# A change to a kernel

A Trainium2 kernel in Tile for eight cores. Each change is traced through the code before it is run; then its result is given, and at the end why.

## The inputs

From the reference program:

~~~python
D_MODEL = 2048
BATCH = 1
SEQ = 512
DEPTH = 1
MEM_LEN = 256
HEAD_DIM = 64
A_WIDTH = 3 * D_MODEL // 8
A_HEADS = A_WIDTH // HEAD_DIM
A_PATTERNS = ((128, 1), (512, 4), (2048, 16))
B_WIDTH = D_MODEL // 4
B_HEADS = B_WIDTH // HEAD_DIM
BLOCK_Q = 128
C_HEADS = 4
C_VW = 3 * D_MODEL // 8
C_DV = C_VW // C_HEADS
C_DK = C_DV // 2
C_KW = C_HEADS * C_DK
C_GATE_RANK = 16
C_GATE_TAU = 16.0
C_CHUNK = 64
MIX_WIDTH = A_WIDTH + B_WIDTH + C_VW
PROJ_SPLITS = (A_WIDTH, A_WIDTH, A_WIDTH, B_WIDTH, B_WIDTH, B_WIDTH, B_HEADS, C_KW, C_KW, C_VW, C_VW, C_GATE_RANK)
PROJ_WIDTH = sum(PROJ_SPLITS)
CROSS_HEADS = 4
CROSS_DH = 128
CROSS_WIDTH = CROSS_HEADS * CROSS_DH
D_FF = ((8 * D_MODEL // 3 + 127) // 128) * 128
CONV_W = 3
REL_BUCKETS = 32
REL_MAX_DIST = 2048
EPS = 1e-6
kernel_name = 'hybrid_dilated_fox_gla_block'
_drawn_inputs = setup_float32
def setup_float32(seed: int = 0) -> dict:
    key = jax.random.key(0)
    ks = jax.random.split(key, 21)
    def nrm(k, shape, scale):
        return jax.random.normal(k, shape, jnp.float32) * scale
    def gain(k, shape):
        return 1.0 + 0.05 * jax.random.normal(k, shape, jnp.float32)
    return {
        'x': nrm(ks[0], (BATCH, SEQ, D_MODEL), 1.0),
        'mem': nrm(ks[1], (BATCH, MEM_LEN, D_MODEL), 1.0),
        'rel_table': nrm(ks[2], (REL_BUCKETS, A_HEADS), 0.5),
        'mem_norm': gain(ks[3], (D_MODEL,)),
        'norm_final': gain(ks[4], (D_MODEL,)),
        'norm_mix': gain(ks[5], (DEPTH, D_MODEL)),
        'w_in': nrm(ks[6], (DEPTH, D_MODEL, PROJ_WIDTH), D_MODEL ** -0.5),
        'f_bias': 3.0 + nrm(ks[7], (DEPTH, B_HEADS), 0.1),
        'c_gate_w2': nrm(ks[8], (DEPTH, C_GATE_RANK, C_KW), C_GATE_RANK ** -0.5),
        'c_gate_b': nrm(ks[9], (DEPTH, C_KW), 0.1),
        'c_norm': gain(ks[10], (DEPTH, C_DV)),
        'w_out': nrm(ks[11], (DEPTH, MIX_WIDTH, D_MODEL), MIX_WIDTH ** -0.5),
        'norm_cross': gain(ks[12], (DEPTH, D_MODEL)),
        'w_cq': nrm(ks[13], (DEPTH, D_MODEL, CROSS_WIDTH), D_MODEL ** -0.5),
        'w_ckv': nrm(ks[14], (DEPTH, D_MODEL, 2 * CROSS_WIDTH), D_MODEL ** -0.5),
        'w_co': nrm(ks[15], (DEPTH, CROSS_WIDTH, D_MODEL), CROSS_WIDTH ** -0.5),
        'norm_ffn': gain(ks[16], (DEPTH, D_MODEL)),
        'w_up': nrm(ks[17], (DEPTH, D_MODEL, 2 * D_FF), D_MODEL ** -0.5),
        'conv_w': nrm(ks[18], (DEPTH, CONV_W, D_FF), CONV_W ** -0.5),
        'conv_b': nrm(ks[19], (DEPTH, D_FF), 0.02),
        'w_down': nrm(ks[20], (DEPTH, D_FF, D_MODEL), D_FF ** -0.5),
    }
def setup_float32(seed=0):
    import zlib
    import numpy as np
    out = dict(_drawn_inputs(seed))
    spreads = {}
    factors = {'mem_norm': 7.73,
     'f_bias': 54.48,
     'c_gate_b': 3.45,
     'c_norm': 2.95,
     'norm_cross': 8.0,
     'conv_b': 36.901,
     'norm_ffn': 8.0}
    for name, (base, spread) in spreads.items():
        noise = np.random.default_rng([zlib.crc32(name.encode()), seed]).standard_normal(out[name].shape)
        drawn = base * np.exp(spread * noise) if base else spread * noise
        out[name] = __import__('jax').numpy.asarray(drawn.astype(out[name].dtype))
    for name, factor in factors.items():
        out[name] = (out[name] * factor).astype(out[name].dtype)
    return out
def setup_inputs():
    return {k: jnp.asarray(v).astype(jnp.bfloat16) for k, v in setup_float32(0).items()}
~~~

## The kernel

This version passes the check below. Parts that the changes do not touch are left out, as marked.

~~~python
import math
import numpy as np
import ml_dtypes
import concourse.bass as bass
from concourse import mybir
G = 2
S, D, KT = 512, 2048, 16
R = S // G
NB = R // 128
NCH = R // 64
RO = R // 8
EPS = 1e-6
# ... lines 13 to 16 left out
BF = mybir.dt.bfloat16
HF = mybir.dt.float16
F32 = mybir.dt.float32
# ... lines 20 to 30 left out
def _bucket(dist):
    d = np.maximum(dist, 1).astype(np.float32)
    large = 16 + (np.log(d / 16) / math.log(2048 / 16) * 16).astype(np.int32)
    return np.where(dist < 16, dist, np.minimum(large, 31)).astype(np.int32)
def _bias_tables():
    t = np.zeros((3, 34, 640), np.float32)
    t[:, 32] = NEG
    for n, top in enumerate((511, 383, 511)):
        for u in range(639):
            d = top - u
            if 0 <= d < S:
                c = int(d <= 128) + int(d % 4 == 0) + int(d % 16 == 0)
                if c:
                    t[n, _bucket(np.array([d]))[0], u] = 1.0
                    hi = np.float32(ml_dtypes.bfloat16(math.log(c)))
# ... lines 46 to 48 left out
class Plan:
    HOP = 0.12
    def __init__(self):
        self.free = {}
        self.flags = {}
        self.slots = {}
        self.ready = 0.0
        self.last = None
        self.queue = []
        self.dma = 0.0
        self.bias = 0.0
    def issue(self, engine, cost, latency=0.0):
        start = max(self.free.get(engine, 0.0), self.ready + (self.HOP if self.last != engine else 0.0))
# ... lines 62 to 69 stand in the diff
            self.dma = max(self.dma, at) + cost
            if f:
                self.flags[f] = self.dma + 2.0
            if f and f == flag:
                break
    def eta(self, flag):
        if flag in self.flags:
            return self.flags[flag]
        t = self.dma
        for at, cost, f in self.queue:
            t = max(t, at) + cost
            if f == flag:
                return t + 2.0
        return None
    def send(self, cost):
        t = self.ready + 0.8
        self.drain(t + 1.0)
        self.dma = max(self.dma, t) + cost
        return self.dma + 1.5
    def add(self, flag, at=None):
        self.flags[flag] = self.ready if at is None else at
    def spawn(self, gen):
        self.threads.append([self.ready, self.last, gen, None, 0.0])
    def run(self, *gens):
        self.threads = threads = [[0.0, None, *(g if isinstance(g, tuple) else (0.0, g))] for g in gens]
        threads[:] = [[t, e, g, None, bias] for t, e, bias, g in threads]
        while threads:
            best = key = None
            for t in threads:
                blocked, at = t[3], t[0]
                if blocked is not None:
                    if isinstance(blocked, str):
                        if not self.slots[blocked]:
                            continue
                    else:
                        etas = [self.eta(f) for f in blocked]
                        if None in etas:
                            continue
                        at = max(at, *etas)
                now = self.free.get("PE", 0.0)
                k = ((max(at, now) if t[4] > 0 else at + t[4]), t[4]) if at <= now else (at, t[4])
                if best is None or k < key:
                    best, key = t, k
            assert best is not None, [t[3] for t in threads]
            if isinstance(best[3], tuple):
                for f in best[3]:
                    if f not in self.flags:
                        self.drain(0.0, f)
                best[0] = max([best[0]] + [self.flags[f] for f in best[3]])
            self.ready, self.last, best[3] = best[0], best[1], None
            try:
                r = next(best[2])
            except StopIteration:
                threads.remove(best)
                continue
            best[0], best[1] = self.ready, self.last
            if isinstance(r, float):
                best[0] = max(best[0], r)
            elif r is not None:
                best[3] = r
class Engine:
    def __init__(self, real, name, plan):
        self._real, self._name, self._plan = real, name, plan
    def __getattr__(self, op):
# ... lines 134 to 136 left out
        def call(*a, **k):
# ... lines 138 to 143 left out
            if self._name == "PE":
                cost = max(n * 0.52e-3 * (4 if op == "matmul" and k["rhs"].dtype == F32 else 1), 0.03)
            elif self._name == "ACT":
                cost, latency = 0.1 + n * 0.84e-3, 0.12
            elif self._name == "POOL":
                cost = 0.1 + n * 1.1e-3
            else:
                src = k.get("in_", k.get("in0", a[1] if len(a) > 1 else None))
                fast = op in ("tensor_copy", "tensor_scalar") and src.space != bass.MemoryType.PSUM
                cost = 0.07 + n * (0.55e-3 if fast else 1.04e-3)
            self._plan.issue(self._name, cost, latency)
# ... lines 155 to 159 left out
def _kernel(tc, ins, outs):
    nc = tc.nc
    F = Plan()
    pool, sync = nc.gpsimd, nc.sync
    pe, dve, act = Engine(nc.tensor, "PE", F), Engine(nc.vector, "DVE", F), Engine(nc.scalar, "ACT", F)
    gp = Engine(nc.gpsimd, "POOL", F)
# ... lines 166 to 171 stand in the diff
    causal_c = nc.inline_tensor(causal.astype(bf16), name="causal_c")
    triu_c = nc.inline_tensor(np.triu(np.ones((64, 64), np.float32)), name="triu_c")
    sel_np = np.zeros((4, 64, 8), np.float32)
    for m in range(4):
        sel_np[m, :, 2 * m:2 * m + 2] = 1.0
    sel_c = nc.inline_tensor(sel_np, name="sel_c")
# ... lines 178 to 181 left out
    const_guard, cp = enter("const", "left")
    wq_guard, wqp = enter("wq", "left")
    pb_guard, pb = enter("attn", "left")
    pa_guard, p1 = enter("proj", "right")
# ... lines 186 to 188 left out
    F.slots = {t: [0.0] * n for t, n in COUNT.items()}
# ... lines 190 to 192 left out
    def slot(tag, shape, dt, name):
# ... lines 194 to 197 left out
        if t > F.ready:
            F.ready = t
# ... lines 200 to 211 left out
    def give(tag):
        F.slots[tag].append(F.ready)
    def wait(*flags):
        if not all(f in F.flags for f in flags):
            yield flags
        F.ready = max([F.ready] + [F.flags[f] for f in flags])
    def until(t):
        if t > F.ready:
            yield float(t)
# ... lines 221 to 225 left out
    def enter_exchange(stream, outs, sems):
        aps = [t[:] for t in outs]
        with tc.collective(replica_groups=GROUPS, shared_outs=aps, sems=sems, stream=stream) as cc:
            cc.wait_entry_barrier(synchronizes=aps)
        return [cc, list(cc.sems)]
    ALL, EACH = dict(repeat="R p f -> S p R f"), dict(rearrange="R p S f -> S p R f")
    def send(block, cost, *parts):
        cc, slots = block
# ... lines 234 to 238 left out
        return F.send(cost)
    def gather(block, dst, src):
        return send(block, size(dst[:]) * 2 / 0.36e6, (dst, src[:], ALL))
# ... lines 242 to 245 left out
    def copy(e, out, in_, scale=None):
        if e is act:
            act.activation(out, in_, ACTF.Copy, scale=1.0 if scale is None else scale)
        elif scale is None:
            dve.tensor_copy(out, in_)
        else:
            dve.tensor_scalar(out=out, in0=in_, scalar1=scale, scalar2=None, op0=ALU.mult)
    wT = [p1.tile([128, KT, 128], BF, name=f"wT{i}") for i in range(3)]
    wT.append(p1.tile([128, KT, 112], BF, name="wT3"))
    wT.append(p1.tile([128, KT, 97], BF, name="wT4"))
    wRc = p1.tile([128, KT, 192], BF, name="wRc")
    O_QA, O_KA, O_VA, O_QB, O_KB, O_VB, O_F = 0, 768, 1536, 2304, 2816, 3328, 3840
    O_CQ, O_CK, O_CV, O_CR, O_GL = 3848, 4232, 4616, 5384, 6152
    ident = cp.tile([128, 128], HF, name="ident")
    identb = p1.tile([128, 128], BF, name="identb")
    grows = cp.tile([32, 128], BF, name="grows")
    gcols = cp.tile([128, 4, KT], BF, name="gcols")
    gains = {n: gcols[:, i, :] for i, n in enumerate(("norm_mix", "mem_norm", "norm_cross", "norm_ffn"))}
    side_t = wqp.tile([128, 2, D], BF, tag="w_co0", bufs=1, name="side")
    side = side_t[0:96, 0, :]
    wck = side_t[:, 1, :].rearrange("p (k c) -> p k c", k=KT)
    xo = side[0:64, :]
    pid = sync.partition_id()
    apid = act.partition_id()
    pair = pid // 2
    for b in range(4):
        e, i = ((sync, pid), (act, apid))[b % 2]
        e.dma_start(out=xo[16 * b:16 * b + 16, :], in_=ins["x"][0, bass.ds(i * 16 + b * 128, 16), :])
    sync.dma_start(out=side[64:96, :], in_=ins["mem"][0, bass.ds(pid * 32, 32), :])
    act.dma_start(out=identb[:], in_=identb_c[:, :])
    act.dma_start(out=gains["norm_mix"], in_=ins["norm_mix"][0].rearrange("(p k) -> p k", k=KT))
    act.preload_act_table_set(TABLE)
    act.dma_start(out=gains["mem_norm"], in_=ins["mem_norm"].rearrange("(p k) -> p k", k=KT))
    for i, n in enumerate(("norm_cross", "norm_ffn")):
# ... lines 280 to 293 stand in the diff
    col(wT[3], 96, 16, slice(O_GL, O_GL + 16), "w3")
    col(wT[4], 0, 96, bass.ds(pair * 96 + O_CK, 96))
    qA = pb.tile([64, S], HF, name="qA")
    kA = pb.tile([128, S], HF, name="kA")
    qH = pb.tile([128, G, R // 2], HF, name="qH")
# ... lines 299 to 301 left out
    Cc = [pb.tile([97, R + 1], F32, name=f"Cc{g}") for g in range(G)]
    states = pb.tile([96, G * NCH + 1, 96], F32, name="states")
    eAB = [pb.tile([128, 8, R], HF, name=f"eAB{g}") for g in range(G)]
    eC = [pb.tile([96, 8, R], HF, name=f"eC{g}") for g in range(G)]
# ... lines 306 to 312 stand in the diff
    a2a = [cp.tile([128, 8, 2 * RO], HF, name=f"a2a{g}") for g in range(G)]
    a_outs = [t[:] for t in (*xg, xm, kvT, *ssaC, *eC, *eAB, *eH, *a2a)]
    a_block = tc.collective(replica_groups=GROUPS, shared_outs=a_outs, sems=32, stream="a")
    acc = a_block.__enter__()
    xa = [acc, list(acc.sems)]
# ... lines 318 to 320 left out
    rel = cp.tile([34, 2], BF, name="rel")
    dve.memset(rel[:], 1.0)
    oh = [pb.tile([34, 640], BF, tag=t, bufs=1, name="oh") for t in ("sg", "osb")]
    fb_b = cp.tile([128, 1], BF, name="fb_b")
    cw2 = cp.tile([16, 96], BF, name="cw2")
    cgb_b = cp.tile([96, 1], BF, name="cgb_b")
    cn_bc = cp.tile([64, 96], BF, name="cn_bc")
    cmask = pb.tile([128, 512], BF, name="cmask")
    triu = cp.tile([64, 64], F32, name="triu")
    sel = cp.tile([64, 8], F32, name="sel")
    with nc.allow_non_contiguous_dma(reason="small vectors"):
        pool.dma_start(out=rel[0:32, 0:1], in_=ins["rel_table"][:, bass.ds(ppid, 1)])
        pool.dma_start(out=rel[0:32, 1:2], in_=ins["rel_table"][:, bass.ds(ppair + 8, 1)])
        pool.dma_start(out=oh[0][:], in_=onehot_c[0, :, :])
        pool.dma_start(out=oh[1][:], in_=onehot_c[bass.ds(phalf + 1, 1), :, :].rearrange("a p r -> (a p) r"))
        pool.dma_start(out=ident[:], in_=ident_c[:, :])
        pool.dma_start(out=cw2[:], in_=ins["c_gate_w2"][0, :, bass.ds(ppair * 96, 96)])
        pool.dma_start(out=cgb_b[:], in_=ins["c_gate_b"][0, bass.ds(ppair * 96, 96)].unsqueeze(1))
        pool.dma_start(out=fb_b[:], in_=ins["f_bias"][0:1, bass.ds(ppid, 1)].to_broadcast([128, 1]))
        pool.dma_start(out=triu[:], in_=triu_c[:, :])
        pool.dma_start(out=cmask[:], in_=causal_c[:, :])
        pool.dma_start(out=cn_bc[:], in_=ins["c_norm"][0:1, bass.ds(phalf * 96, 96)].to_broadcast([64, 96]))
        pool.dma_start(out=sel[:], in_=sel_c[bass.ds(ppair, 1), :, :].rearrange("a p r -> (a p) r"))
    acc.wait_entry_barrier(synchronizes=a_outs)
    a_block.__exit__(None, None, None)
    onesb = cp.tile([128, 128], BF, name="onesb")
    dve.memset(onesb[:], 1.0)
    eps_t = cp.tile([128, 1], F32, name="eps_t")
    dve.memset(eps_t[:], EPS)
    onesf = cp.tile([128, 128], F32, name="onesf")
    dve.memset(onesf[:], 1.0)
    fb = cp.tile([128, 1], F32, name="fb")
    cgb = cp.tile([96, 1], F32, name="cgb")
    toe = [pb.tile([128, 512], F32, name=f"toe{h}") for h in range(2)]
    pidv = dve.partition_id()
    halfv = pidv % 2
    halfa = apid % 2
    w_cq = wqp.tile([128, KT, 512], BF, name="w_cq")
# ... lines 359 to 366 stand in the diff
        col(wRc, 96, 96, bass.ds(pid * 96 + O_CR, 96), "wc", after)
        col(wT[2], 0, 64, bass.ds(pid * 64 + O_QB, 64))
        col(wT[2], 64, 64, bass.ds(pid * 64 + O_KB, 64), "w2")
        for t, o in ((0, O_QA), (1, O_KA)):
            col(wT[t], 0, 64, bass.ds(pid * 64 + o, 64))
            col(wT[t], 64, 64, bass.ds(pair * 64 + (o + 512), 64), f"w{t}")
        yield from wait("toe_out")
        wRa = W["a"] = p1.tile([128, KT, 192], BF, tag="wRa", bufs=1, name="wRa")
        col(wRa, 0, 64, bass.ds(pid * 64 + O_VA, 64))
        col(wRa, 64, 64, bass.ds(pair * 64 + (O_VA + 512), 64))
        col(wRa, 128, 64, bass.ds(pid * 64 + O_VB, 64), "wa")
        bulk_load(wck, ins["w_ckv"][0].rearrange("(p k) c -> p k c", k=KT), 1.56, "wck")
        wout = ins["w_out"][0]
        bulk_load(woH[:], wout[512:768, :].rearrange("(r p) c -> p r c", p=64), 0.4)
        t = pb.tile([128, 2, 8, 256], BF, name="wo")
        bulk_load(t[0:64, 0], wout[0:512, :].rearrange("(r p) c -> p r c", p=64), 0.8)
        bulk_load(t[64:128, 0], wout[768:1280, :].rearrange("(r p) c -> p r c", p=64), 0.8)
        bulk_load(t[0:96, 1], wout[1280:2048, :].rearrange("(r p) c -> p r c", p=96), 1.2, "wo")
        wo["AB"], wo["C"] = t[:, 0], t[0:96, 1]
        yield from wait("sss0")
        for k in range(0, KT, 4):
            if k == CQ:
# ... lines 389 to 394 stand in the diff
            sync.dma_start(out=cws[20 + i:21 + i, 64:112], in_=src[bass.ds(pid * FC + 640, 48)].unsqueeze(0))
    def inv_sqrt(out, ss, n):
        act.activation(out, ss, ACTF.Ln, bias=eps_t[0:out.shape[0], :], scale=1.0 / n)
# ... lines 398 to 400 left out
    xv = [t[:].rearrange("p r (k b f) -> p k b r f", b=NB, f=16) for t in xg]
    def blocks(g):
        yield from wait(f"x{g}")
        for k in range(0, KT, 4):
            for b in range(NB):
                o = xc[g][:, k:k + 4, b, :].rearrange("p k (r f) -> p k r f", f=16)
# ... lines 407 to 412 stand in the diff
        junk2 = pb.tile([96, D // 2], BF, tag="sbuf_s", bufs=3, name="junk2")
        ss = pb.tile([96, 4], F32, name="ss")
        act.activation(junk[:], side[:, 0:D // 2], ACTF.Square, accum_out=ss[:, 0:1])
        dve.tensor_tensor_reduce(out=junk2[:], in0=side[:, D // 2:D], in1=side[:, D // 2:D], scale=1.0, scalar=0.0,
                                 op0=ALU.mult, op1=ALU.add, accum_out=ss[:, 1:2])
# ... lines 418 to 420 left out
        dve.tensor_scalar(out=dg[:, 0, :], in0=identb[0:96, 0:96], scalar1=ss[:, 3:4], scalar2=None, op0=ALU.mult)
        dve.scalar_tensor_tensor(out=dg[:, 1, :], in0=identb[0:96, 0:96], scalar=ss[:, 3:4], in1=dg[:, 0, :],
                                 op0=ALU.mult, op1=ALU.subtract)
        ps = []
        for hk in range(2):
# ... lines 426 to 429 left out
            ps.append(p)
        def out(n, halves, gain):
            t = pb.tile([128, KT, 32], HF, tag="pT", bufs=3, name="xn0")
            w = KT // len(halves)
            dst = (*xg, xm)[n]
            for i, p in enumerate(halves):
                k = slice(i * w, i * w + w)
                dve.tensor_tensor(out=t[:, k, :], in0=p, in1=gains[gain][:, k].unsqueeze(2).to_broadcast([128, w, 32]), op=ALU.mult)
                part = slice(i * w * 32, (i + 1) * w * 32)
                F.add(f"x{n}" if i + 1 == len(halves) else f"x{n}a",
                      send(xa, 2.9 / len(halves), (dst[:, :, part], t[:, k, :].rearrange("p k f -> p (k f)"), ALL)))
# ... lines 441 to 446 stand in the diff
        yield from own_rows()
        gt = yield from glp([128, 32], BF, name="gp")
# ... lines 449 to 455 left out
                pe.matmul(p[:, k, :], lhsT=sidek[:, k, :], rhs=dg[:, h, 64:96], start=(h == 0), stop=(h == 1))
        yield
# ... lines 458 to 464 stand in the diff
            for c0 in (0, 320):
                ps = yield from glp([1, 320], name="vecp")
                pe.matmul(ps[:], lhsT=rel[:, h:h + 1], rhs=oh[h][:, c0:c0 + 320], start=True, stop=True)
                dve.tensor_copy(vec[:, c0:c0 + 320], ps[:])
                give("gla")
            v = vec
            src = bass.AP(tensor=v.tensor, offset=v.offset + 127, ap=[list(v.ap[0]), [-1, 128], [1, 512]])
            pool.dma_start(out=toe[h][:], in_=src)
            yield
        F.add("toe", F.ready + 6.0)
        F.add("toe_out", 0.0)
# ... lines 476 to 487 left out
    def rproj(b, w, n):
        yield from wait(f"xc{b // NB}")
        yield from wait(f"w{w}")
        ps = yield from big([128, n], name="rp")
        for k in range(KT):
            pe.matmul(ps[:], lhsT=xc[b // NB][:, k, b % NB, :], rhs=W[w][:, k, :], start=(k == 0), stop=(k == KT - 1))
# ... lines 494 to 496 left out
    def proj_cq(g):
        st = sts[g]
        ps = yield from tproj(g, 3, 112)
        def evacuate():
# ... lines 501 to 507 left out
            F.add(f"gate{g}")
# ... lines 509 to 520 left out
    def proj_rc(b):
        g, j = divmod(b, NB)
# ... lines 523 to 563 left out
    def gates(g):
        st = sts[g]
        yield from wait(f"gate{g}", f"ck{g}", *([f"f{g - 1}"] if g else []))
        gate = yield from glp([96, R], name="gate")
# ... lines 568 to 591 left out
    def gla(g):
# ... lines 593 to 618 left out
        at = yield from glp([64, NCH, 64], name="atp")
# ... lines 620 to 634 left out
        yield from wait(*[f"rc{g * NB + j}" for j in range(NB)])
# ... lines 636 to 645 left out
        gp.tensor_tensor(out=sg[:], in0=sg[:], in1=r, op=ALU.mult)
        gp.tensor_tensor(out=sg[:], in0=sg[:], in1=cn_bc[:].unsqueeze(1).to_broadcast([64, NCH, 96]), op=ALU.mult)
# ... lines 648 to 674 left out
        sent = gather(xa, ssa, ss)
        F.add(f"sss{g}")
        gp.tensor_tensor(out=osb[:], in0=osb[:], in1=sg[:], op=ALU.mult)
# ... lines 678 to 695 left out
    def soft_attn(q, k, nk, bias, vcol, dst, last, flag, pT):
# ... lines 697 to 710 left out
        dve.tensor_scalar(out=p[:, 0:nk], in0=p[:, 0:nk], scalar1=sm[:, 1:2], scalar2=None, op0=ALU.mult)
# ... lines 712 to 721 left out
        def values():
# ... lines 723 to 729 left out
            F.add(flag)
# ... lines 731 to 733 left out
    def probs(g, n):
# ... lines 735 to 738 left out
        if not pts:
            pts.append(p1.tile([128, 5, 4, 128], HF, tag="xc0", bufs=1, name="pTs"))
# ... lines 741 to 745 left out
    def attn_b(g, j):
        b = g * NB + j
        yield from wait(f"p2{g}", f"f{g}")
        mix_tiles(g)
        nk = 128 * (b + 1)
        yield from soft_attn(qB[:, b * 128:(b + 1) * 128], kB[:, 0:nk], nk,
                             cmask[:, 384 - 128 * b:384 - 128 * b + nk], 128, mAB[g][64:128, j * 128:(j + 1) * 128], b,
                             f"ab{g}{j}", lambda: probs(g, j))
    def attn_a(g, j):
        b = g * NB + j
        yield from wait(f"p0{g}", f"p1{g}", "toe")
        mix_tiles(g)
        nk = 128 * (b + 1)
        yield from soft_attn(qA[:, b * 128:(b + 1) * 128], kA[0:64, 0:nk], nk,
                             toe[0][:, 384 - 128 * b:384 - 128 * b + nk], 0, mAB[g][0:64, j * 128:(j + 1) * 128], b,
                             f"aa{g}{j}", lambda: probs(g, 2 + j))
    def attn_h(g):
        yield from wait(f"p0{g}", f"p1{g}", "toe")
        mix_tiles(g)
        nk = 256 * (g + 1)
        yield from soft_attn(qH[64:128, g, :], kA[64:128, 0:nk], nk,
                             toe[1][:, 256 - 256 * g:256 - 256 * g + nk], 64, mH[g][:], g * NB + 1,
                             f"ah{g}", lambda: probs(g, 4))
    def chain(*gens):
# ... lines 770 to 783 stand in the diff
            if k % 4 == 3:
                yield
        F.add("kvmm")
        def evacuate():
            yield
            kvs = cp.tile([128, 256], HF, name="kvs")
            copy(pick(), kvs[:], ps[:])
            give("big")
            yield from wait("ms0", "msC0")
            F.add("kv", gather(xa, kvT, kvs))
        F.spawn(evacuate())
    xoT = cp.tile([128, KT, 64], BF, name="xoT")
    def own_rows():
        ps = yield from att([128, KT, 64], BF, name="xop")
# ... lines 798 to 813 left out
    xres = [cp.tile([128, KT, RO], F32, name=f"xres{g}") for g in range(G)]
    q4 = cp.tile([128, 4, 160], HF, name="q4")
    dve.memset(q4[:], 0.0)
    ops = {}
    def out_proj(g, part):
# ... lines 819 to 835 left out
        def evacuate():
            src = pb.tile([128, 8, 2 * RO], HF, tag="a2asrc", bufs=2, name="a2asrc")
            copy(pick(), src[:].rearrange("p s (a q) -> p a s q", q=16),
                 ps[:].rearrange("p t (b s q) -> p (t b) s q", b=NB, q=16))
            give("big")
            yield
            F.add(f"a2a{g}", exchange(xa, a2a[g], src))
        if part:
            F.spawn(evacuate())
    def residual_in(g):
        yield from wait(f"a2a{g}")
        d = a2a[g]
        dve.tensor_tensor(out=xres[g][:], in0=d[:].rearrange("p r (t f) -> p (r t) f", t=2),
                          in1=xoT[:, :, g * RO:(g + 1) * RO], op=ALU.add)
# ... lines 850 to 862 left out
    def gained(g, gain, tag, bufs=1):
# ... lines 864 to 866 left out
    def cross(g):
# ... lines 868 to 886 left out
        dve.scalar_tensor_tensor(out=q4[:, :, 0:RO], in0=qp[:], scalar=128.0 ** -0.5,
                                 in1=rb.unsqueeze(1).to_broadcast([128, 4, RO]), op0=ALU.mult, op1=ALU.mult)
# ... lines 889 to 895 left out
        st = cp.tile([128, 4], F32, tag="crst", bufs=1, name="crst")
        dve.tensor_reduce(out=st[:, 0:1], in_=sp[:], op=ALU.max, axis=AX.X, negate=True)
        yield
        p = cp.tile([128, 256], HF, tag="crp", bufs=1, name="crp")
# ... lines 900 to 903 left out
        dve.tensor_scalar(out=p[:], in0=p[:], scalar1=st[:, 2:3], scalar2=None, op0=ALU.mult)
# ... lines 905 to 909 left out
        pT = cp.tile([128, 2, 128], HF, tag="crpT", bufs=1, name="crpT")
# ... lines 911 to 913 left out
        op = yield from att([128, 4, RO], name="crop")
        for h in range(4):
            for mb in range(2):
                pe.matmul(op[:, h, :], lhsT=Vm[:, mb, h, :], rhs=pT[:, mb, h * RO:(h + 1) * RO], start=(mb == 0), stop=(mb == 1))
        yield
        oT = cp.tile([128, 4, RO], HF, tag="croT", bufs=1, name="croT")
# ... lines 920 to 923 left out
        dp_ = yield from att([128, KT, RO], name="codp")
        for c in range(KT):
            for h in range(4):
                pe.matmul(dp_[:, c, :], lhsT=w_co[h // 2][:, h % 2, c * 128:(c + 1) * 128], rhs=oT[:, h, :], start=(h == 0), stop=(h == 3))
# ... lines 928 to 934 left out
        xg = gained(g, "norm_ffn", "xn")
# ... lines 936 to 938 left out
        try:
            next(rb_gen)
        except StopIteration as e:
# ... lines 942 to 948 stand in the diff
            dve.tensor_tensor(out=t[:, k], in0=xg[:, k], in1=rb.unsqueeze(1).to_broadcast([128, w, RO]), op=ALU.mult)
            F.add((f"x2{g}a", f"x2{g}")[i], send(xb[0], 1.45, (ex[g][:, :, i * w * RO:(i + 1) * w * RO],
                                                             t[:, k].rearrange("p k f -> p (k f)"), ALL)))
        give("cross")
    def split_residual(g):
# ... lines 954 to 963 stand in the diff
        n = 5 * i + t if t < 5 else 20 + i
        return cw[:, n:n + 1]
    def taps():
        yield from wait("wcq")
        ps = yield from glp([128, 24], BF, name="cwp")
        pe.transpose(ps[:], cws[:], identb[:24, :24])
        yield
        dve.tensor_copy(cw[:], ps[:])
        give("gla")
        F.add("taps")
    def consts():
        yield from wait("sx1")
        pool.memset(qB[64:97, :], 0.0)
        pool.memset(kB[64:97, :], 0.0)
        pool.memset(qB[64:65, :], -1.0)
        pool.memset(qB[96:97, :], -1.0)
        pool.memset(Cc[0][:, 0:1], 0.0)
        pool.memset(states[:, 0, :], 0.0)
        dve.tensor_copy(fb[:], fb_b[:])
        dve.tensor_copy(cgb[:], cgb_b[:])
        yield
    ORDER = (((proj_cq, None), (proj_ck, None), (proj_rc, 0), (proj_rc, 1), 2, 0, 1, (proj_ra, 0), (proj_ra, 1)),
             ((proj_cq, None), (proj_ck, None), (proj_rc, 0), (proj_rc, 1), 2, 0, 1, (proj_ra, 0), (proj_ra, 1)))
    def project(g):
        for step in ORDER[g]:
            if step in (0, 1, 2):
                yield from proj_a(g, step)
            else:
                proj, b = step
                yield from (proj(g) if b is None else proj(g * NB + b))
        F.add(f"g{g}")
    def out(g, part):
        yield from wait(*((f"mix{g}", f"opc{g}") if part else (f"mixC{g}", "wo", *([f"op{g - 1}"] if g else []))))
        yield from out_proj(g, part)
# ... lines 998 to 1008 stand in the diff
        pe.matmul(warm[:], lhsT=onesb[:], rhs=onesb[:], start=True, stop=True)
    guards = {}
    def load_co():
        nonlocal w_co
        yield from wait("kvmm", "ms0", "msC0")
        w_co = [wqp.tile([128, 2, D], BF, tag=f"w_co{h}", bufs=1, name=f"w_co{h}") for h in range(2)]
# ... lines 1015 to 1052 stand in the diff
        halo = fp.tile([128, 6, 2], F32, name="halo")
        dve.memset(halo[:], 0.0)
        nf_bc = fp.tile([128, 256], BF, name="nf_bc")
        pool.dma_start(out=nf_bc[:], in_=ins["norm_final"][bass.ds(ppid * 256, 256)].unsqueeze(0).to_broadcast([128, 256]))
# ... lines 1057 to 1065 stand in the diff
            if k == KT // 2:
                yield from wait(f"x2{g}")
            pe.matmul(ps, lhsT=w[:, k, :], rhs=x[:, k], start=(k == 0), stop=(k == KT - 1))
            if k % 4 == 3:
                yield
    def ffn_up(g, tiles):
        x = ex[g][:].rearrange("p r (k b f) -> p k b r f", b=NB, f=16)
        for t in tiles:
            yield from wait(f"wu{t // 2}" if t < 5 else "wum")
            if t < 5:
                ps = yield from big([128, 2, R], name="up")
                c = slice(t % 2 * 128, t % 2 * 128 + 128)
                yield from up_mm(g, ps[:, 0, :], wG[t // 2][:, :, c], x)
                yield from up_mm(g, ps[:, 1, :], wV[t // 2][:, :, c], x)
                gate, val = ps[:, 0, :], ps[:, 1, :]
            else:
# ... lines 1082 to 1094 stand in the diff
            dve.tensor_copy(gs[lo:hi, 0:2], halo[lo:hi, t, :])
            act.copy(gs[lo:hi, 2:R + 2], gate)
            yield
            c1 = fp.tile([128, R], F32, tag="c1", bufs=2, name="c1")
            dve.tensor_scalar(out=c1[lo:hi, :], in0=gs[lo:hi, 0:R], scalar1=tap(0, t)[lo:hi],
                              scalar2=tap(3, t)[lo:hi], op0=ALU.mult, op1=ALU.add)
            dve.scalar_tensor_tensor(out=c1[lo:hi, :], in0=gs[lo:hi, 1:R + 1], scalar=tap(1, t)[lo:hi], in1=c1[lo:hi, :],
                                     op0=ALU.mult, op1=ALU.add)
            dve.scalar_tensor_tensor(out=c1[lo:hi, :], in0=gs[lo:hi, 2:R + 2], scalar=tap(2, t)[lo:hi], in1=c1[lo:hi, :],
                                     op0=ALU.mult, op1=ALU.add)
            dve.tensor_copy(halo[lo:hi, t, :], gs[lo:hi, R:R + 2])
            yield
            sl = fp.tile([128, R], F32, tag="sl", bufs=2, name="sl")
            dve.tensor_scalar(out=sl[lo:hi, :], in0=c1[lo:hi, :], scalar1=-40.0, scalar2=None, op0=ALU.max)
            act.activation(sl[lo:hi, :], sl[lo:hi, :], ACTF.Exp, scale=-1.0)
            act.activation(sl[lo:hi, :], sl[lo:hi, :], ACTF.Ln, bias=1.0)
            act.activation(sl[lo:hi, :], sl[lo:hi, :], ACTF.Exp, scale=-1.0)
# ... lines 1112 to 1123 stand in the diff
        yield from until(sent)
        ps = yield from glp([128, NB, 256], HF, name="slabp")
        dv = d[:].rearrange("p r (t b q) -> p t b r q", t=2, b=NB)
        dc = fp.tile([128, 2, NB, 8, 16], HF, tag="slabc", bufs=1, name="slabc")
# ... lines 1128 to 1130 left out
        for t in range(2):
            for b in range(NB):
                pe.transpose(ps[:, b, t * 128:(t + 1) * 128], dc[:, t, b].rearrange("p r q -> p (r q)"), ident[:])
        yield
        s = fp.tile([128, NB, 256], F32, name=f"slab{g}")
# ... lines 1136 to 1138 left out
        F.add(f"slab{g}")
    def ffn_down(g):
        for _ in range(NB):
# ... lines 1142 to 1156 stand in the diff
        F.add(f"down{g}")
    def tail(g, j, ps):
        z = fp.tile([128, 256], F32, tag="fz", bufs=2, name="fz")
        yf = fp.tile([128, 129], F32, tag="y", bufs=2, name="y")
        y = yf[:, 0:128].bitcast(BF)
        junk = fp.tile([128, 256], F32, tag="fjunk", bufs=2, name="fjunk")
# ... lines 1163 to 1165 left out
        dve.tensor_tensor(out=y, in0=z[:], in1=nf_bc[:], op=ALU.mult)
        yield
        ye = yes[g][j]
        yield from until(send(xcx[0], 1.5, (ye, yf[:], ALL)))
        tot = fp.tile([128, 2], F32, tag="ftot", bufs=2, name="ftot")
# ... lines 1171 to 1175 left out
        o = ye[:, :, 0:128].bitcast(BF)
        for r in range(0, 8, 4):
            dve.tensor_scalar(out=o[:, r:r + 3, :], in0=o[:, r:r + 3, :], scalar1=tot[:, 1:2], scalar2=None, op0=ALU.mult)
# ... lines 1179 to 1181 left out
    def run_tails(j):
        for g in range(G):
            yield from wait(f"down{g}{j}")
            yield from tail(g, j, dps[g][j])
    dps = [[], []]
    def residuals():
        yield from wait("x20", "dn")
# ... lines 1189 to 1195 stand in the diff
        gd.__exit__(None, None, None)
~~~

## The check

Each version is built for the chip and then run in the instruction-level simulator with its race detector on. The run must end, and the outputs must be finite and agree with the reference within bounds. A version can fail by a data race, a semaphore race, a deadlock, NaN or inf, wrong values, a read of memory that it has not written, or a refusal by the build. The simulator fills memory that was never written with NaN and refuses most reads of bytes that still belong to an earlier tile. Tile gives a tile its slot at its first write; tiles of one tag take their slots in the order in which the code first writes them, while other ready work may be reordered; a deadlock over slots is found when the kernel is built. The race detector takes semaphore waits and drains, with what follows from them, as order. Queue order serves between TensorE's matmuls and transposes, except in the row-tile case below; on another engine it does not order a compute instruction's write after an earlier compute instruction's read, whatever the distance. It also counts as data races, when nothing orders them, two engines on one PSUM bank and 32-partition quadrant, reads included; two matmuls from different row tiles of one tiling mode into one bank and quadrant; and two Pool instructions in which different Q7 cores both read or both write the same 16 partitions, the cores being counted from each operand's start partition. A wait on an engine's compute instruction covers its earlier compute instructions. Most reads of SBUF or PSUM bytes last written under another tensor's name are refused, padding included.

## Change 1, to the kernel above

~~~diff
--- before.py
+++ after.py
@@ -62,8 +62,8 @@
         self.free[engine] = start + cost
         self.ready = start + cost + latency
         self.last = engine
-    def load(self, cost, flag=None):
-        self.queue.append((self.ready, cost, flag))
+    def load(self, cost, flag=None, at=None):
+        self.queue.append((self.ready if at is None else at, cost, flag))
     def drain(self, until, flag=None):
         while self.queue and (flag or max(self.dma, self.queue[0][0]) <= until):
             at, cost, f = self.queue.pop(0)
@@ -166,6 +166,7 @@
     bf16 = ml_dtypes.bfloat16
     onehot_c = nc.inline_tensor(_bias_tables(), name="onehot_c")
     eye = np.eye(128, dtype=np.float32)
+    odd_c = nc.inline_tensor(np.repeat(np.eye(2, dtype=np.float32)[:, None], 48, 1), name="odd_c")
     ident_c = nc.inline_tensor(eye.astype(np.float16), name="ident_c")
     identb_c = nc.inline_tensor(eye.astype(bf16), name="identb_c")
     causal = np.where(np.arange(512)[None, :] <= np.arange(128)[:, None] + 384, 0.0, NEG).astype(np.float32)
@@ -280,14 +281,14 @@
         act.dma_start(out=grows[i * KT:(i + 1) * KT, :], in_=ins[n][0].rearrange("(k p) -> k p", p=128))
     F.dma = 4.4
     bulk = []
-    def bulk_load(out, in_, cost=1.56, flag=None, after=None):
+    def bulk_load(out, in_, cost=1.56, flag=None, after=None, at=None):
         i = sync.dma_start(out=out, in_=in_)
         depth = 3 if len(bulk) < 20 else 2
         for dep in ([bulk[-depth]] if len(bulk) >= depth else []) + ([after] if after is not None else []):
             tc.add_manual_dep(i.ins, dep.ins.name, mybir.DependencyInfo(
                 mybir.DependencyClass.Sync, mybir.DependencyReason.DATA), reason="bulk loads")
         bulk.append(i)
-        F.load(cost, flag)
+        F.load(cost, flag, at)
     def col(t, lo, n, src, flag=None, after=None):
         bulk_load(t[:, :, lo:lo + n], w_in[:, :, src], max(0.9, n * 1.46 / 64), flag, after)
     col(wT[3], 0, 96, bass.ds(pair * 96 + O_CQ, 96))
@@ -306,7 +307,7 @@
     eH = [pb.tile([64, 8, R // 2], HF, name=f"eH{g}") for g in range(G)]
     woH = pb.tile([64, 4, 256], BF, name="woH")
     ssaC = [pb.tile([64, 8, NCH], F32, name=f"ssaC{g}") for g in range(G)]
-    xg = [p1.tile([128, 8, KT * RO], HF, name=f"xg{g}") for g in range(G)]
+    xg = [wqp.tile([128, 8, KT * RO], HF, name=f"xg{g}") for g in range(G)]
     xc = [p1.tile([128, KT, NB, 128], HF, tag=f"xc{g}", bufs=1, name=f"xc{g}") for g in range(G)]
     xm = wqp.tile([128, 8, KT * 32], HF, tag="w_co1", bufs=1, name="xm")
     kvT = cp.tile([128, 8, 256], HF, name="kvT")
@@ -359,8 +360,8 @@
     wo, W = {}, {"c": wRc}
     CQ = 8
     def loads():
-        yield from wait("x1")
-        after = xa[0].last_trigger
+        yield from wait("sx1")
+        after = triggers[0]
         with nc.allow_non_contiguous_dma(reason="one gate column"):
             col(wT[4], 96, 1, bass.ds(pid + O_F, 1), "w4", after)
         col(wRc, 0, 96, bass.ds(pid * 96 + O_CV, 96), None, after)
@@ -389,6 +390,7 @@
                 yield from wait("ms0", "msC0")
             bulk_load(w_cq[:, k:k + 4, :], ins["w_cq"][0].rearrange("(k p) c -> p k c", p=128)[:, k:k + 4, :],
                       1.56, "wcq" if k == 12 else None)
+        sync.dma_start(out=odd[:], in_=odd_c[bass.ds(pid % 2, 1), :, :].rearrange("a p r -> (a p) r"))
         for i in range(4):
             src = ins["conv_w"][0, i] if i < 3 else ins["conv_b"][0]
             sync.dma_start(out=cws[5 * i:5 * i + 5, :], in_=src[bass.ds(pid * FC, 640)].rearrange("(t p) -> t p", p=128))
@@ -407,6 +409,7 @@
                 gp.tensor_copy(o, xv[g][:, k:k + 4, b])
             yield
         F.add(f"xc{g}")
+    triggers = []
     def prep():
         yield from until(6.4)
         junk = pb.tile([96, D // 2], BF, tag="sbuf_s", bufs=3, name="junk")
@@ -441,6 +444,7 @@
         for n in range(2):
             out(n, [p[:, :, n * 32:n * 32 + 32] for p in ps], "norm_mix")
             F.add(f"sx{n}")
+            triggers.append(xa[0].last_trigger)
             yield
         give("att")
         give("att")
@@ -458,7 +462,7 @@
         out(2, [p[:]], "mem_norm")
         give("att")
     def toeplitz():
-        yield from wait("x0")
+        yield from wait("gate1")
         vecs = p1.tile([1, 2, 640], F32, tag="wRa", bufs=1, name="vec")
         for h in range(2):
             vec = vecs[:, h, :]
@@ -770,14 +774,14 @@
         for g in gens:
             yield from g
     def attention(g):
-        return [chain(attn_h(g), attn_b(g, 1)), attn_a(g, 0), chain(attn_b(g, 0), attn_a(g, 1))]
+        return [chain(attn_b(g, 1), attn_b(g, 0), attn_h(g)), attn_a(g, 0), attn_a(g, 1)]
     def send_mix(g):
         yield from wait(f"ab{g}0", f"ab{g}1", f"aa{g}0", f"aa{g}1", f"ah{g}")
         F.add(f"mix{g}", send(xa, 1.9, (eAB[g], mAB[g][:], ALL), (eH[g], mH[g][:], ALL)))
         F.add(f"ms{g}")
     Vm = cp.tile([128, 2, 4, 128], HF, name="Vm")
     def memory_kv():
-        yield from wait("x2", "wck")
+        yield from wait("x2", "wck", "p21")
         ps = yield from big([128, 256], name="kvps")
         for k in range(KT):
             pe.matmul(ps[:], lhsT=wck[:, k, :], rhs=xmv[:, k], start=(k == 0), stop=(k == KT - 1))
@@ -942,7 +946,7 @@
             rb = e.value
         yield
         t = cp.tile([128, KT, RO], HF, tag="x2T", bufs=2, name="x2T")
-        yield from wait("fu")
+        yield from wait("exb")
         w = KT // 2
         for i in range(2):
             k = slice(i * w, i * w + w)
@@ -954,10 +958,11 @@
         h = fp.tile([128, 8, 2 * RO], HF, tag="x2src", bufs=2, name="x2src")
         act.copy(h[:].rearrange("p r (t f) -> p (r t) f", t=2), xres[g][:])
         return x2s[g], exchange(xcx[0], x2s[g], h)
-    ex = {}
+    ex = xg
     xb, xcx, xd, x2s = [None], [None], [None], []
     fpool = [None]
     cws = cp.tile([24, 128], BF, name="cws")
+    odd = cp.tile([48, 2], F32, name="odd")
     cw = cp.tile([128, 24], F32, name="cw")
     dve.memset(cws[:], 0.0)
     def tap(i, t):
@@ -998,11 +1003,11 @@
         F.add(f"op{g}" if part else f"opc{g}")
     def ffn():
         yield from wait("x20a")
-        yield from ffn_up(0, range(6))
+        yield from ffn_up(0, TILES[0])
         yield from wait("x21a")
-        yield from ffn_up(1, range(1))
+        yield from ffn_up(1, TILES[1][:1])
         yield from ffn_down(0)
-        yield from ffn_up(1, range(1, 6))
+        yield from ffn_up(1, TILES[1][1:])
         yield from ffn_down(1)
     warm = plain("big", [128, 128], F32, "warm")
     for _ in range(24):
@@ -1015,38 +1020,47 @@
         for k in range(4):
             bulk_load(w_co[k // 2][:, k % 2, :], ins["w_co"][0].rearrange("(k p) c -> p k c", p=128)[:, k, :],
                       1.56, "wco" if k == 3 else None)
+    def open_ffn():
+        yield from wait("g0", "g1", "xc0", "xc1")
+        xb[0] = enter_exchange("b", ex, 4)
+        F.add("exb")
     def switch_up():
         nonlocal wV, wG, wM
         yield from wait("g0", "g1", "kvmm", "taps", "ab10", "ab11", "aa10", "aa11", "ah1")
         pa_guard.__exit__(None, None, None)
         guards['fu'], fu = enter("ffu", "right", reuse_waits="tile")
-        for g in range(G):
-            ex[g] = fu.tile([128, 8, KT * RO], HF, name=f"ex{g}")
-        xb[0] = enter_exchange("b", [ex[0], ex[1]], 4)
         COLS = ((0, 256), (256, 256), (512, 128))
-        wG, wV = [], []
-        for c, n in COLS:
-            wG.append(fu.tile([128, KT, n], BF, name=f"wG{c}"))
-            wV.append(fu.tile([128, KT, n], BF, name=f"wV{c}"))
-        wM = fu.tile([128, KT, 112], BF, name="wM")
+        wG, wV = [None] * 3, [None] * 3
+        wM = None
+        order = []
+        for w, c in ((wG, 0), (wV, 0), (wG, 2), (wV, 1), (None, 0), (wG, 1), (wV, 2)):
+            order.append(c)
+            if w is None:
+                wM = fu.tile([128, KT, 112], BF, name="wM")
+            else:
+                w[c] = fu.tile([128, KT, COLS[c][1]], BF, name=f"w{len(order)}")
         w_up = ins["w_up"][0].rearrange("(k p) c -> p k c", p=128)
         dve.memset(wM[:, :, 48:64], 0.0)
         for i, (c, n) in enumerate(COLS):
             for w, o in ((wG, FF), (wV, 0)):
                 for k in range(0, KT, 8):
                     bulk_load(w[i][:, k:k + 8, :], w_up[:, k:k + 8, bass.ds(pid * FC + (o + c), n)], 1.56,
-                              f"wu{i}" if w is wV and k else None)
+                              f"wu{i}" if w is wV and k else None, at=F.flags["p11"] + 3.0 if i == 0 else None)
         bulk_load(wM[:, :, 0:48], w_up[:, :, bass.ds(pid * FC + 640, 48)], 1.1)
         bulk_load(wM[:, :, 64:112], w_up[:, :, bass.ds(pid * FC + (FF + 640), 48)], 1.1, "wum")
         F.add("fu")
     def switch_down():
-        nonlocal fp, wD, wDm, halo, nf_bc, ea
+        nonlocal fp, wD, wDm, amm, ep, halo, nf_bc, ea
         yield from wait("op0", "op1", "a2a0", "a2a1", "Vm", "wo")
         pb_guard.__exit__(None, None, None)
         guards['dn'], fp = enter("dn", "left", reuse_waits="tile")
         wD = fp.tile([128, 8, 5, 256], BF, name="wD")
-        wDm = fp.tile([48, 8, 256], BF, name="wDm")
-        ea = [fp.tile([128 if t < 5 else 48, 8, R], BF, name=f"ea{t}") for t in range(6)]
+        wDm = fp.tile([112, 4, 256], BF, name="wDm")
+        dve.memset(wDm[32:64], 0.0)
+        amm = fp.tile([112, R], BF, name="amm")
+        dve.memset(amm[32:64], 0.0)
+        ep = fp.tile([112, 4, R], BF, name="ep")
+        ea = [fp.tile([128 if t < 5 else 112, 8, R], BF, name=f"ea{t}") for t in range(6)]
         x2s.extend(fp.tile([128, 8, 2 * RO], HF, name=f"x2slab{g}") for g in range(G))
         yes.extend([fp.tile([128, 8, 129], F32, name=f"ye{g}{j}") for j in range(NB)] for g in range(G))
         xcx[0] = enter_exchange("c", [*ea, *x2s, *yes[0], *yes[1]], 12)
@@ -1057,9 +1071,10 @@
         wdn = ins["w_down"][0].rearrange("(r q) c -> r q c", q=FC)
         for r in range(8):
             bulk_load(wD[:, r, :, :], wdn[r, 0:640, :].rearrange("(t p) c -> p t c", p=128), 1.0)
-        bulk_load(wDm[:], wdn[:, 640:688, :].rearrange("r p c -> p r c"), 0.6, "wd")
+        for a in range(2):
+            bulk_load(wDm[64 * a:64 * a + 48], wdn[a:8:2, 640:688, :].rearrange("r p c -> p r c"), 0.4, "wd" if a else None)
         F.add("dn")
-    wV = wG = wM = w_co = fp = wD = wDm = halo = nf_bc = ea = None
+    wV = wG = wM = w_co = fp = wD = wDm = amm = ep = halo = nf_bc = ea = None
     yes = []
     def up_mm(g, ps, w, x):
         for k in range(KT):
@@ -1082,13 +1097,15 @@
                 ps = yield from big([112, R], name="upm")
                 yield from up_mm(g, ps[:], wM[:], x)
                 gate, val = ps[64:112, :], ps[0:48, :]
-            post[6 * g + t] = (g, t, gate, val)
+            post[g, t] = gate, val
             F.add(f"up{g}{t}")
+    TILES = ((0, 1, 2, 3, 4, 5), (0, 1, 2, 3, 5, 4))
     post = {}
     def ffn_act(half):
         for n in range(half, 12, 2):
-            yield from wait(f"up{n // 6}{n % 6}", "dn")
-            g, t, gate, val = post[n]
+            g, t = n // 6, TILES[n // 6][n % 6]
+            yield from wait(f"up{g}{t}", "dn")
+            gate, val = post[g, t]
             m, lo = (128, 0) if t < 5 else (48, 64)
             hi = lo + m
             gs = fp.tile([128, R + 2], F32, tag="gs", bufs=2, name="gs")
@@ -1112,12 +1129,23 @@
             yield
             sv = fp.tile([128, R], F32, tag="sv", bufs=2, name="sv")
             dve.tensor_tensor(out=sv[0:m, :], in0=c1[lo:hi, :], in1=sl[lo:hi, :], op=ALU.mult)
-            am = fp.tile([m, R], BF, tag=f"am{m}", bufs=2, name="am")
-            dve.tensor_tensor(out=am[:], in0=val, in1=sv[0:m, :], op=ALU.mult)
+            if t < 5:
+                am = fp.tile([128, R], BF, tag="am", bufs=2, name="am")
+                dve.tensor_tensor(out=am[:], in0=val, in1=sv[0:m, :], op=ALU.mult)
+            else:
+                am = amm
+                for a in range(2):
+                    dve.scalar_tensor_tensor(out=am[64 * a:64 * a + 48, :], in0=val, scalar=odd[0:48, a:a + 1], in1=sv[0:m, :],
+                                             op0=ALU.mult, op1=ALU.mult)
             give("big")
             if g:
                 yield from wait("down0")
-            F.add(f"ea{g}{t}", gather((xcx, xd)[g][0], ea[t], am))
+            sent = gather((xcx, xd)[g][0], ea[t], am)
+            if t == 5:
+                yield from until(sent)
+                pairs = ea[5][:].rearrange("p (m a) f -> p m a f", a=2)
+                gp.tensor_tensor(out=ep[:], in0=pairs[:, :, 0], in1=pairs[:, :, 1], op=ALU.add)
+            F.add(f"ea{g}{t}", None if t == 5 else sent)
     slab = {}
     def residual(g):
         d, sent = split_residual(g)
@@ -1142,15 +1170,17 @@
             t = yield from att([128, 256], name="down")
             dps[g].append(t)
         yield from wait("wd")
-        for t, j in [(t, j) for t in range(3) for j in range(NB)] + [(t, j) for j in range(NB) for t in range(3, 6)]:
+        order = TILES
+        T = order[g]
+        for t, j in [(t, j) for t in T[:3] for j in range(NB)] + [(t, j) for j in range(NB) for t in T[3:]]:
             yield from wait(f"ea{g}{t}")
-            for r in range(8):
-                pe.matmul(dps[g][j][:], lhsT=ea[t][:, r, j * 128:(j + 1) * 128],
+            for r in range(8 if t < 5 else 4):
+                pe.matmul(dps[g][j][:], lhsT=(ea[t] if t < 5 else ep)[:, r, j * 128:(j + 1) * 128],
                           rhs=wD[:, r, t, :] if t < 5 else wDm[:, r, :],
-                          start=(t == 0 and r == 0), stop=(t == 5 and r == 7))
+                          start=(t == 0 and r == 0), stop=(t == order[g][-1] and r == 7 - 4 * (t == 5)))
                 if r % 4 == 3:
                     yield
-            if t == 5:
+            if t == order[g][-1]:
                 F.add(f"down{g}{j}")
         if g == 0:
             xd[0] = enter_exchange("d", ea, 6)
@@ -1189,7 +1219,7 @@
         yield from residual(0)
         yield from wait("x21")
         yield from residual(1)
-    F.run(prep(), consts(), taps(), load_co(), loads(), toeplitz(), blocks(0), blocks(1), project(0), (4.0, project(1)), (2.0, memory_kv()),
+    F.run(prep(), consts(), taps(), load_co(), open_ffn(), loads(), toeplitz(), blocks(0), blocks(1), project(0), (4.0, project(1)), (2.0, memory_kv()),
           out(0, 0), out(0, 1), (5.0, out(1, 0)), out(1, 1), (6.0, ffn()), *attention(0), gla(0), send_mix(0), values_mem(), switch_up(), (-20.0, cross(0)), *attention(1), gla(1), gates(0), gates(1),
           send_mix(1), cross(1), switch_down(), ffn_act(0), ffn_act(1), residuals(), run_tails(0), run_tails(1))
     for gd in (guards["dn"], guards["fu"], psum_guard, wq_guard, const_guard):
~~~

### Trace

1. The diff, in order.
- `load` takes `at`, a number in the planner only.
- `odd_c` is a (2, 48, 2) fp32 constant in DRAM.
- `bulk_load` forwards `at`.
- `xg` moves from `p1` to `wqp`.
- `loads` waits for `sx1` and takes `triggers[0]`; it also loads `odd`.
- `prep` fills `triggers`.
- `toeplitz` waits for `gate1`.
- `attention` is regrouped, and `memory_kv` also waits for `p21`.
- `cross` waits for `exb`, and `ex = xg`.
- `open_ffn` enters stream b.
- `switch_up` allocates its weights in another order.
- `switch_down` has `wDm` [112,4,256], `amm`, `ep` and a 112-row `ea[5]`.
- `TILES` makes group 1 run tile 5 before tile 4.
- `ffn_act` masks tile 5 into two halves and sums pairs on Pool.
- `ffn_down` uses four matmuls for tile 5.

2. Space. `xg` is 8·512·2 = 8192 B per tile, 16 KiB for two. `wq` gains 16 KiB. `proj` loses it, and `fu` loses the same through the old `ex`. The sums const+wq+attn+proj, const+wq+attn+fu and const+wq+dn+fu are therefore level. In `dn`, `wDm` goes from 4096 to 2048 B, `ep` adds 2048, `amm` adds 512, and the two `am48` buffers (1024) vanish, so the net is −512 B. `odd` is 8 B before padding. No growth that matters.

3. Can stream b overwrite `xg` while a core still reads it? The readers printed are the copies in `blocks`, through `xv`. `open_ffn` has `wait("g0", "g1", "xc0", "xc1")`, and `xc{g}` is added after the last copy is written. `tc.collective(..., shared_outs=aps)` names both `xg`, so local readers precede the barrier, and a remote core's write follows every core's entry. `cross` sends only after `exb`. Stream a's writes into `xg` landed before those copies could read them. `ffn_up` reads `ex[g][:]`, and a list indexes like the dict. Closed by the barrier.

4. `triggers`: for n=0 one entry is appended, for n=1 another, and `F.add("sx1")` is followed by the append before the next `yield`. When `loads` wakes, `triggers[0]` exists. The weaker dependency only lets loads start earlier, into tiles `wT` and `wRc` that have no earlier tenant. Closed.

5. Does `toeplitz` after `gate1` form a ring? `loads` stops at `wait("toe_out")`. Before that point it has already issued w4, wc, w2, w0 and w1. `gate1` needs `proj_cq(1)`, whose `wT[3]` load is issued earlier still, plus `x1`. `proj_ra` waits for `wa` before asking for a `big` slot, because `rproj` prints both waits first, so it holds no bank. `memory_kv` waits for `x2`, `wck` and `p21` before `big`, and `p21` needs only w2. No ring among the flags.

6. A slot question in the same place: `oh` sits in tags `sg` and `osb`, one buffer each, and `gla` later writes `sg` and `osb` tiles. Could `gla(0)` write `sg` before `toeplitz` has issued its reads of `oh`? `gla(0)` prints a wait for `rc0` and `rc1` before its products on `sg`. Those need `wc`, two loads of about 2.2 µs behind w4, then two projections of 16·192 columns, besides the `gates` chain. `proj_cq(1)` needs only `x1a`, `x1` and w3, and runs while project(0) stands blocked on weights, its bias being 4. The four `vec` matmuls then follow at bias 0. The first write of `sg` is in left-out lines, so this rests on timing; an inverted order would be a slot deadlock candidate. The printed numbers favour the safe order.

7. `vecs` and `wRa` share tag `wRa`. `toe_out` still comes after both DMAs of `toe`, so the tag order holds.

8. `attention`: the same five calls with the same `probs` indices. `attn_b` does not need `toe`, so putting it first removes a delay. `send_mix` still waits for all five flags. Closed.

9. `switch_up`: `F.flags["p11"]` must exist. `aa10` is awaited, and `attn_a(1, 0)` waits for `p11`. The seven allocations cover wG 0,2,1, wV 0,1,2 and wM, with distinct names w1 to w4, w6 and w7. The load loop indexes by i, with widths 256, 256 and 128 matching `COLS`. Closed.

10. Tile 5 values. On an even core `odd` rows are [1,0]; on an odd core [0,1]. `amm[0:48] = val·odd0·sv` and `amm[64:112] = val·odd1·sv`. Rows 32:64 are zeroed first, so rows 48:64 stay 0 and all 112 rows are written. The instruction has `val` from PSUM and only `sv` as an SBUF tensor input; `odd` starts in the same quadrant. Output starts 0 and 64 are in order.

11. `ep[:, m] = ea[5][:, 2m] + ea[5][:, 2m+1]`: rows 0:48 hold rank 2m, rows 64:112 rank 2m+1. `wdn[a:8:2, 640:688]` puts rank 2m+a at rows 64a. For m=0 ranks 0 and 1 pair, for m=3 ranks 6 and 7. Rows 48:64 are zero in `wDm` too. Adding an exact zero loses nothing. Pool reads and writes SBUF from partition 0, so each core keeps to its own partitions.

12. Reuse of `ea[5]`, `amm` and `ep` in group 1. `ffn_down(0)` waits for `ea05`, added after the Pool sum is issued, so the sum precedes `enter_exchange("d", ea, 6)`. Group 1 waits for `down0`. Rewriting `amm` and `ep` is ordered by tile tracking against the gather and the matmuls. `halo[5]` is written by half 1 at n=5 and read by half 0 at n=10; `up15` is issued after `ffn_down(0)`, hence after n=5.

13. Accumulation: group 0 ends with tile 5 at r=3, since 7−4=3; group 1 ends with tile 4 at r=7, and tile 5 in between neither starts nor stops. Start is always t=0, r=0. Each bank j is finished when `down{g}{j}` is added. K=112 from partition 0 is legal.

14. Weighing: the values, barriers and spaces close. The riskiest new access is the remote write into `xg`, closed by stream b's entry barrier after `xc0` and `xc1`. What remains is the timing-dependent `oh`/`sg` order of step 6, a possible deadlock that the printed costs make unlikely. A pass is the forecast.

Verdict before the run: it passes the check (chance of passing: 75 in 100).

### Result

The version passed the check.

## Why change 1 passed

A near version deadlocked:

~~~text
concourse.bass_interp.DeadlockException: Deadlock detected!
Tile wu0_1469 (needed by I-1478, InstDMACopy from kernel.py::285) is waiting for a slot of tag 'wu0' (without tag= or offset=, a tile's tag is its name) of pool 'ffu' (bufs=1); all of that tag's slots are held by wu0_1468.
If the tiles on a line above must be live at the same time, raise bufs= for their tag or give some of them another tag.
Core 0, ins I-1479, InstDMACopy from kernel.py::285 deadlocked waiting for instruction I-1478, InstDMACopy from kernel.py::285 to start in instruction I-1479
[cut]
~~~

From that version to this one:

~~~diff
--- before.py
+++ after.py
@@ -1033,9 +1033,11 @@
         wG, wV = [None] * 3, [None] * 3
         wM = None
+        order = []
         for w, c in ((wG, 0), (wV, 0), (wG, 2), (wV, 1), (None, 0), (wG, 1), (wV, 2)):
+            order.append(c)
             if w is None:
                 wM = fu.tile([128, KT, 112], BF, name="wM")
             else:
-                w[c] = fu.tile([128, KT, COLS[c][1]], BF, name=f"wu{c}")
+                w[c] = fu.tile([128, KT, COLS[c][1]], BF, name=f"w{len(order)}")
         w_up = ins["w_up"][0].rearrange("(k p) c -> p k c", p=128)
         dve.memset(wM[:, :, 48:64], 0.0)
~~~

The place where this could most easily have broken is the naming of the weight tiles in `switch_up`. A tile without `tag=` or `offset=` takes its name as its tag, as the message says, and pool `ffu` gives that tag one slot. Beside `wM`, the loop makes six weight tiles over `(wG, 0), (wV, 0), (wG, 2), (wV, 1), (None, 0), (wG, 1), (wV, 2)`, so each column index occurs once for `wG` and once for `wV`.

The near version named them `f"wu{c}"`. `wG[0]` and `wV[0]` then shared tag `wu0`, and likewise for 1 and 2. Both must live at once: `ffn_up` reads `wG[t // 2]` and `wV[t // 2]` for the same `t`. The message shows it: `wu0_1469` waits for a slot held by `wu0_1468`, and the blocked instruction is a load. The reads that would free `wu0_1468` come later in the program than that load.

Here `order.append(c)` runs before every tile, so `f"w{len(order)}"` gives w1, w2, w3, w4, w6 and w7, with `wM` in the fifth place. Six distinct names mean six tags, each with its own slot. The rule comes from the message. Tile finds this while building, so nothing reaches a chip.

The trace in hindsight. The deciding step is 9: "distinct names w1 to w4, w6 and w7". It gives the right names but does not say that the name is the slot tag, and step 14 ranks the remote write into `xg` as the riskiest access instead.

Step 5 goes beyond the printed lines in "`proj_ra` waits for `wa` before asking for a `big` slot, because `rproj` prints both waits first": `rproj` prints `wait(f"xc{b // NB}")` and `wait(f"w{w}")`, and whether `proj_ra` goes through it with `wa` stands in left-out lines. Its "`p21` needs only w2" is false: `ORDER` runs step 2 of `project(1)` only after `proj_cq`, `proj_ck` and two `proj_rc` calls, so it stands behind their weights too, which are also issued before `wait("toe_out")`.

Step 6 rested on left-out lines and planner timing; the pass settles its `oh`/`sg` doubt for this build. Step 12's order of `up15` after n=5 rests on printed lines: `ffn` runs `ffn_down(0)`, which waits for `ea05`, before `ffn_up(1, TILES[1][1:])`. The sums in steps 2, 11 and 13 recount correctly.

To carry over. When a change allocates tiles in a loop without `tag=` or `offset=`, list the names the loop produces, since each name is a tag with `bufs` slots, and check that no more tiles than those slots must live together under one name.
